# Reordered start-up, adaLN and FFN steps in the tensor engine's schedule, with weight loads, vector-engine consumers and the expert gather regrouped to match

A Trainium2 kernel in raw Bass, reviewed for correctness before it was run.

## The reference

~~~python
import jax, jax.numpy as jnp
from jax import lax
import numpy as np
D_MODEL = 1024
BATCH = 1
SEQ = 256
DEPTH = 2
DEC_BATCH = 8
DEC_SEQ = 1
PAST_LEN = 2048
PAGE_SIZE = 128
D_A = D_MODEL // 2
D_B = D_MODEL // 2
CONV_A = 3
CONV_B = 31
D_IN = 3 * D_A + 2 * D_B
POOL_WINDOWS = (2, 4, 8, 16)
N_POOL = len(POOL_WINDOWS)
POOL_GROUP = D_MODEL // N_POOL
POOL_CTX = max(POOL_WINDOWS) - 1
D_FF = 2816
N_EXPERTS = 8
TOP_K = 2
D_FF_EXPERT = 3584
MOE_BLOCK = 128
N_EVEN = (DEPTH + 1) // 2
N_ODD = DEPTH // 2
EPS = 1e-6
kernel_name = "hybrid_conv_pool_moe_adaln_step"
def rmsnorm(x, g):
    xf = x.astype(jnp.float32)
    y = xf * lax.rsqrt(jnp.mean(xf * xf, axis=-1, keepdims=True) + EPS)
    return (y * g.astype(jnp.float32)).astype(x.dtype)
def layernorm(x, g, b):
    xf = x.astype(jnp.float32)
    mu = jnp.mean(xf, axis=-1, keepdims=True)
    var = jnp.mean(jnp.square(xf - mu), axis=-1, keepdims=True)
    y = (xf - mu) * lax.rsqrt(var + EPS)
    return (y * g.astype(jnp.float32) + b.astype(jnp.float32)).astype(x.dtype)
def causal_depthwise_conv(u, buf, w):
    k = w.shape[0]
    upad = jnp.concatenate([buf.astype(u.dtype), u], axis=1)
    y = lax.conv_general_dilated(upad, w[:, None, :].astype(u.dtype), (1,), 'VALID',
                                 dimension_numbers=('NWC', 'WIO', 'NWC'),
                                 feature_group_count=u.shape[-1])
    return y, upad[:, upad.shape[1] - (k - 1):]
def conv_pair_mixer(h, buf_a, buf_b, w_in, w_conv_a, w_conv_b, b_conv_b, ln_g, ln_b, w_out):
    u = h @ w_in
    a_b, a_c, a_x, b_v, b_g = jnp.split(u, [D_A, 2 * D_A, 3 * D_A, 3 * D_A + D_B], axis=-1)
    ya, new_a = causal_depthwise_conv(a_c * a_x, buf_a, w_conv_a)
    ya = a_b * ya
    glu = b_v * jax.nn.sigmoid(b_g)
    yb, new_b = causal_depthwise_conv(glu, buf_b, w_conv_b)
    yb = jax.nn.silu(layernorm(yb + b_conv_b, ln_g, ln_b))
    y = jnp.concatenate([ya, yb], axis=-1) @ w_out
    return y, new_a, new_b
def pool_mixer(h, buf, start_pos, w_pool, scale):
    n, t, d = h.shape
    upad = jnp.concatenate([buf.astype(h.dtype), h], axis=1)
    cs = jnp.cumsum(upad.astype(jnp.float32), axis=1)
    cs = jnp.concatenate([jnp.zeros((n, 1, d), jnp.float32), cs], axis=1)
    pos = start_pos + jnp.arange(t)
    hf = h.astype(jnp.float32)
    off = POOL_CTX + 1
    groups = []
    for gi, win in enumerate(POOL_WINDOWS):
        sl = slice(gi * POOL_GROUP, (gi + 1) * POOL_GROUP)
        s = cs[:, off:off + t, sl] - cs[:, off - win:off - win + t, sl]
        cnt = jnp.minimum(pos + 1, win).astype(jnp.float32)[None, :, None]
        groups.append(s / cnt - hf[..., sl])
    diff = jnp.stack(groups, axis=2).astype(h.dtype)
    y = jnp.einsum('ntgc,gcd->ntgd', diff, w_pool).reshape(n, t, d)
    return y * scale, upad[:, upad.shape[1] - POOL_CTX:]
def swiglu(h, w_gate, w_up, w_down):
    return (jax.nn.silu(h @ w_gate) * (h @ w_up)) @ w_down
def moe_swiglu(h, w_router, b_router, w_gate, w_up, w_down):
    n, t, d = h.shape
    T = n * t
    xt = h.reshape(T, d)
    logits = xt.astype(jnp.float32) @ w_router.astype(jnp.float32) + b_router.astype(jnp.float32)
    probs = jax.nn.softmax(logits, axis=-1)
    top_p, top_e = lax.top_k(probs, TOP_K)
    top_p = top_p / jnp.sum(top_p, axis=-1, keepdims=True)
    flat_e = top_e.reshape(-1).astype(jnp.int32)
    flat_tok = jnp.repeat(jnp.arange(T, dtype=jnp.int32), TOP_K)
    flat_p = top_p.reshape(-1)
    order = jnp.argsort(flat_e, stable=True)
    se = flat_e[order]
    counts = jnp.zeros((N_EXPERTS,), jnp.int32).at[flat_e].add(1)
    padded = (counts + MOE_BLOCK - 1) // MOE_BLOCK * MOE_BLOCK
    pend = jnp.cumsum(padded)
    pstart = pend - padded
    ustart = jnp.cumsum(counts) - counts
    dest = pstart[se] + jnp.arange(T * TOP_K, dtype=jnp.int32) - ustart[se]
    n_blocks = -(-(T * TOP_K) // MOE_BLOCK) + N_EXPERTS
    n_slots = n_blocks * MOE_BLOCK
    slot_tok = jnp.full((n_slots,), T, jnp.int32).at[dest].set(flat_tok[order])
    slot_p = jnp.zeros((n_slots,), jnp.float32).at[dest].set(flat_p[order])
    block_e = jnp.minimum(jnp.searchsorted(pend, jnp.arange(n_blocks) * MOE_BLOCK, side='right'),
                          N_EXPERTS - 1).astype(jnp.int32)
    x_ext = jnp.concatenate([xt, jnp.zeros((1, d), xt.dtype)], axis=0)
    xs = x_ext[slot_tok].reshape(n_blocks, MOE_BLOCK, d)
    def expert_block(args):
        xb, e = args
        return swiglu(xb, w_gate[e], w_up[e], w_down[e])
    ys = lax.map(expert_block, (xs, block_e)).reshape(n_slots, d)
    out = jnp.zeros((T + 1, d), jnp.float32).at[slot_tok].add(ys.astype(jnp.float32) * slot_p[:, None])
    return out[:T].astype(h.dtype).reshape(n, t, d)
def _trunk(x, c, st_a, st_b, st_c, start_pos, p):
    new_a, new_b, new_c = [], [], []
    cs = jax.nn.silu(c)
    for i in range(DEPTH):
        j = i // 2
        mod = (cs @ p['w_ada'][i] + p['b_ada'][i])[:, None, :]
        sh_m, sc_m, g_m, sh_f, sc_f, g_f = jnp.split(mod, 6, axis=-1)
        h = rmsnorm(x, p['norm_mix'][i]) * (1 + sc_m) + sh_m
        if i % 2 == 0:
            y, na, nb = conv_pair_mixer(h, st_a[j], st_b[j], p['w_in'][j], p['w_conv_a'][j],
                                        p['w_conv_b'][j], p['b_conv_b'][j], p['ln_b_g'][j],
                                        p['ln_b_b'][j], p['w_out'][j])
            new_a.append(na)
            new_b.append(nb)
        else:
            y, nc = pool_mixer(h, st_c[j], start_pos, p['w_pool'][j], p['pool_scale'][j])
            new_c.append(nc)
        x = x + g_m * y
        h = rmsnorm(x, p['norm_ffn'][i]) * (1 + sc_f) + sh_f
        if i % 2 == 0:
            f = swiglu(h, p['w_ffn_gate'][j], p['w_ffn_up'][j], p['w_ffn_down'][j])
        else:
            f = moe_swiglu(h, p['w_router'][j], p['b_router'][j], p['w_exp_gate'][j],
                           p['w_exp_up'][j], p['w_exp_down'][j])
        x = x + g_f * f
    y = rmsnorm(x, p['norm_out'])
    return y, jnp.stack(new_a), jnp.stack(new_b), jnp.stack(new_c)
def setup_inputs(seed: int = 0) -> dict:
    key = jax.random.key(seed)
    ks = jax.random.split(key, 32)
    f32 = jnp.float32
    nrm = lambda k, s, sc: jax.random.normal(k, s, f32) * sc
    D = D_MODEL
    return {
        "x_prompt": nrm(ks[0], (BATCH, SEQ, D), 1.0),
        "x_sample": nrm(ks[1], (DEC_BATCH, DEC_SEQ, D), 1.0),
        "state_a": nrm(ks[2], (N_EVEN, DEC_BATCH, CONV_A - 1, D_A), 1.0),
        "state_b": nrm(ks[3], (N_EVEN, DEC_BATCH, CONV_B - 1, D_B), 0.5),
        "state_c": nrm(ks[4], (N_ODD, DEC_BATCH, POOL_CTX, D), 1.0),
        "c_prompt": nrm(ks[5], (BATCH, D), 1.0),
        "c_sample": nrm(ks[6], (DEC_BATCH, D), 1.0),
        "w_ada": nrm(ks[7], (DEPTH, D, 6 * D), 0.5 * D ** -0.5),
        "b_ada": nrm(ks[8], (DEPTH, 6 * D), 0.02),
        "norm_mix": 1.0 + nrm(ks[9], (DEPTH, D), 0.02),
        "norm_ffn": 1.0 + nrm(ks[10], (DEPTH, D), 0.02),
        "norm_out": 1.0 + nrm(ks[11], (D,), 0.02),
        "w_in": nrm(ks[12], (N_EVEN, D, D_IN), D ** -0.5),
        "w_conv_a": nrm(ks[13], (N_EVEN, CONV_A, D_A), CONV_A ** -0.5),
        "w_conv_b": nrm(ks[14], (N_EVEN, CONV_B, D_B), CONV_B ** -0.5),
        "b_conv_b": nrm(ks[15], (N_EVEN, D_B), 0.02),
        "ln_b_g": 1.0 + nrm(ks[16], (N_EVEN, D_B), 0.02),
        "ln_b_b": nrm(ks[17], (N_EVEN, D_B), 0.02),
        "w_out": nrm(ks[18], (N_EVEN, D_A + D_B, D), (D_A + D_B) ** -0.5),
        "w_ffn_gate": nrm(ks[19], (N_EVEN, D, D_FF), D ** -0.5),
        "w_ffn_up": nrm(ks[20], (N_EVEN, D, D_FF), D ** -0.5),
        "w_ffn_down": nrm(ks[21], (N_EVEN, D_FF, D), D_FF ** -0.5),
        "w_pool": nrm(ks[22], (N_ODD, N_POOL, POOL_GROUP, POOL_GROUP), POOL_GROUP ** -0.5),
        "pool_scale": 1.0 + nrm(ks[23], (N_ODD, D), 0.1),
        "w_router": nrm(ks[24], (N_ODD, D, N_EXPERTS), D ** -0.5),
        "b_router": nrm(ks[25], (N_ODD, N_EXPERTS), 0.01),
        "w_exp_gate": nrm(ks[26], (N_ODD, N_EXPERTS, D, D_FF_EXPERT), D ** -0.5),
        "w_exp_up": nrm(ks[27], (N_ODD, N_EXPERTS, D, D_FF_EXPERT), D ** -0.5),
        "w_exp_down": nrm(ks[28], (N_ODD, N_EXPERTS, D_FF_EXPERT, D), D_FF_EXPERT ** -0.5),
    }
def reference(x_prompt, x_sample, state_a, state_b, state_c, c_prompt, c_sample,
              w_ada, b_ada, norm_mix, norm_ffn, norm_out, w_in, w_conv_a, w_conv_b, b_conv_b,
              ln_b_g, ln_b_b, w_out, w_ffn_gate, w_ffn_up, w_ffn_down, w_pool, pool_scale,
              w_router, b_router, w_exp_gate, w_exp_up, w_exp_down):
    p = {
        'w_ada': w_ada, 'b_ada': b_ada, 'norm_mix': norm_mix, 'norm_ffn': norm_ffn,
        'norm_out': norm_out, 'w_in': w_in, 'w_conv_a': w_conv_a, 'w_conv_b': w_conv_b,
        'b_conv_b': b_conv_b, 'ln_b_g': ln_b_g, 'ln_b_b': ln_b_b, 'w_out': w_out,
        'w_ffn_gate': w_ffn_gate, 'w_ffn_up': w_ffn_up, 'w_ffn_down': w_ffn_down,
        'w_pool': w_pool, 'pool_scale': pool_scale, 'w_router': w_router, 'b_router': b_router,
        'w_exp_gate': w_exp_gate, 'w_exp_up': w_exp_up, 'w_exp_down': w_exp_down,
    }
    nb = x_prompt.shape[0]
    dt = x_prompt.dtype
    z_a = jnp.zeros((N_EVEN, nb, CONV_A - 1, D_A), dt)
    z_b = jnp.zeros((N_EVEN, nb, CONV_B - 1, D_B), dt)
    z_c = jnp.zeros((N_ODD, nb, POOL_CTX, D_MODEL), dt)
    y_prompt, pa, pb, pc = _trunk(x_prompt, c_prompt, z_a, z_b, z_c, 0, p)
    y_sample, sa, sb, sc = _trunk(x_sample, c_sample, state_a, state_b, state_c, PAST_LEN, p)
    return (y_prompt, y_sample, pa, sa, pb, sb, pc, sc)
_drawn_inputs = setup_inputs
def setup_inputs(seed=0):
    import zlib
    import numpy as np
    out = dict(_drawn_inputs(seed))
    spreads = {}
    factors = {'norm_out': 22.027,
     'b_conv_b': 8.0,
     'ln_b_g': 24.739,
     'ln_b_b': 27.187,
     'norm_ffn': 5.357,
     'pool_scale': 9.843,
     'b_router': 8.0}
    for name, (base, spread) in spreads.items():
        noise = np.random.default_rng([zlib.crc32(name.encode()), seed]).standard_normal(out[name].shape)
        drawn = base * np.exp(spread * noise) if base else spread * noise
        out[name] = __import__('jax').numpy.asarray(drawn.astype(out[name].dtype))
    for name, factor in factors.items():
        out[name] = (out[name] * factor).astype(out[name].dtype)
    return out
~~~

## The kernel before

This version passed the check below.

Parts that the change does not touch are left out, as marked.

~~~python
from contextlib import ExitStack
import concourse.bass as bass
from concourse import mybir
F32 = mybir.dt.float32
I32 = mybir.dt.int32
ALU = mybir.AluOpType
ACT = mybir.ActivationFunctionType
ENG = mybir.EngineType
AX_X = mybir.AxisListType.X
P = 128
D = 1024
DT = D // P
NP = 256
NS = 8
NT = NP + NS
NC = 1 + NS
DA = 512
CT = DA // P
KA, KB = 3, 31
WINDOWS = (2, 4, 8, 16)
CTX = max(WINDOWS) - 1
DFF = 2816
FT = DFF // P
NE = 8
DFE = 3584
EPS = 1e-6
ROOT_MEAN = D ** -0.5
UNIT = 2048
RING = 14
BLK = 512
KH = 2
NARROW, WIDE = 96, 160
GRP = 32
QUAD = 4
SPAN = DFE // QUAD
SPLIT = ((0, 512), (512, 384))
GMAX = WIDE // GRP
DQ = D // QUAD
DOWN_UNITS = DFE // (2 * P)
EXPERT_LOADS = 4 * DT + DOWN_UNITS
LOAD_SEMS = EXPERT_LOADS // 2
TILES = ((0, P), (P, P), (NP, NS))
IN_ORDER = (4, 3, 1, 2, 0)
FFN_STEPS = -(-DFF // BLK)
SUPER = 4 * BLK
SUPERS = 6 * D // SUPER
def ada_steps(layer, sb):
    return [("ada", layer, sb, k) for k in range(DT)] + [("turn", layer, sb)]
def schedule():
    steps = [("cond",), ("ada", 0, 0, 0), ("params",), ("ada", 0, 0, 1)]
    for i in range(4):
        steps += [("x", 2 * i), ("x", 2 * i + 1), ("ada", 0, 0, 2 + i)]
    steps += [("norm0",), ("ada", 0, 0, 6), ("states",), ("ada", 0, 0, 7), ("turn", 0, 0)]
    for i, blk in enumerate(IN_ORDER):
        steps.append(("in", blk))
        if i in (1, 3):
            steps += ada_steps(0, 1 + i // 2)
    steps += [("ln_sum",), ("out", 0, 0), ("ln_ssq",), ("out", 1, 0), ("out", 0, 1), ("out", 1, 1)]
    late = ada_steps(1, 0)
    steps += late[:4] + [("gate", 0), ("up", 0), ("new_ab",)] + late[4:6] + [("gate", 1), ("up", 1)] + late[6:]
    late = ada_steps(1, 1)
    for i in range(2, FFN_STEPS):
        steps += [("gate", i), ("up", i)] + late[3 * (i - 2):3 * (i - 1)]
    steps += [("state_c",), ("down", 0), ("down", 1)] + ada_steps(1, 2)
    return steps
def expert_loads():
    starts, at = [], 0
    for kind in ("gate0", "up0", "gate1", "up1", "down"):
        n = DOWN_UNITS if kind == "down" else DT
        size = UNIT if kind == "down" else QUAD * SPLIT[int(kind[-1])][1]
        for i in range(n):
            starts.append((kind, i, at, size))
            at += size
    assert at % (RING * UNIT) == 0 and len(starts) == EXPERT_LOADS
    return starts, at
LOADS, EXPERT_SPAN = expert_loads()
def loads_before(end):
    at = end - RING * UNIT
# ... lines 79 to 81 left out
def ffn_tiles(i):
    return range(4 * i, min(4 * i + 4, FT))
def weight_stream(w_ada, w_in, w_out, w_gate, w_up, w_down, w_pool):
    units = []
    def block(w, c0, cols=BLK):
        rows = w.shape[0] // P
        for k0 in range(0, rows, 4):
            kn = min(4, rows - k0)
            units.append((w[k0 * P:(k0 + kn) * P, c0:c0 + cols].rearrange("(k p) n -> p k n", p=P), kn, cols))
    for step in schedule():
        if step[0] == "ada":
            _, layer, sb, k = step
            units.append((w_ada[layer][k * P:(k + 1) * P, sb * SUPER:(sb + 1) * SUPER]
                          .rearrange("p (k n) -> p k n", k=4), 4, BLK))
        elif step[0] in ("in", "down"):
            block({"in": w_in, "down": w_down}[step[0]][0], step[1] * BLK)
        elif step[0] == "out":
            block(w_out[0][step[2] * DA:(step[2] + 1) * DA, :], step[1] * BLK)
        elif step[0] in ("gate", "up"):
            c0 = step[1] * BLK
            block((w_gate if step[0] == "gate" else w_up)[0], c0, min(BLK, DFF - c0))
    units.append((w_pool[0].rearrange("g (k p) n -> p (g k) n", p=P), 8, 256))
    return units
GATE_BANKS = {3: (0, 1, 2), 5: (0, 1, 2, 3, 4)}
UP_BANKS = (3, 4, 5)
TURN_BANKS = {3: ((6, 7, 6), (0, 1, 2)), 5: ((5, 6, 7, 5, 6), (0, 1, 2, 3, 4))}
OUT_BANKS = {3: (6, 7), 5: (5, 6, 7)}
PLACE_BANKS = ((3, 4, 5, 6), (7, 3, 4, 5))
OUT0_BANKS = (3, 4, 5, 0, 6, 7, 2, 1)
def step_of(g, groups):
    return 1 + GMAX - groups if g == groups - 1 else 1
def bank_uses():
    u = []
    turn = [0]
    def tiles(labels):
        for label in labels:
            u.append((label, turn[0] % 6))
            turn[0] += 1
    for step in schedule():
        if step[0] == "cond":
            u.append(("cond", 0))
        elif step[0] == "params":
            u.append(("params", 1))
        elif step[0] == "x":
            u.append((f"x{step[1]}", (2, 3, 4, 5, 0, 1, 2, 3)[step[1]]))
        elif step[0] == "states":
            u += [("state_b0", 4), ("state_b1", 5), ("state_a", 0)]
        elif step[0] == "norm0":
            u.append(("ssq0", 1))
        elif step[0] == "ada":
            if step[3] == 0:
                u.append((f"acc{step[1]}_{step[2]}", 7))
        elif step[0] == "turn":
            u.append((f"turn{step[1]}_{step[2]}", 6))
        elif step[0] == "in":
            tiles(f"in{step[1]}_{t}" for t in range(4))
        elif step[0] == "out" and step[2] == 0:
            u += [(f"out{4 * step[1] + t}", OUT0_BANKS[4 * step[1] + t]) for t in range(4)]
        elif step == ("out", 1, 1):
            u.append(("ssq1", 3))
            turn[0] = 4
        elif step[0] == "down":
            tiles(f"down{4 * step[1] + t}" for t in range(4))
            if step[1]:
                tiles(["ssq2"])
        elif step[0] in ("gate", "up"):
            tiles(f"{step[0]}{t}" for t in ffn_tiles(step[1]))
        elif step[0] in ("ln_sum", "ln_ssq"):
            u.append((step[0], 2 if step[0] == "ln_sum" else 1))
        elif step[0] == "new_ab":
            tiles(["new_a_prompt", "new_a_sample", "new_b_prompt", "new_b_sample"])
        elif step[0] == "state_c":
# ... lines 154 to 164 left out
def build(nc, x_prompt, x_sample, state_a, state_b, state_c, c_prompt, c_sample, w_ada, b_ada, norm_mix,
          norm_ffn, norm_out, w_in, w_conv_a, w_conv_b, b_conv_b, ln_b_g, ln_b_b, w_out, w_ffn_gate,
          w_ffn_up, w_ffn_down, w_pool, pool_scale, w_router, b_router, w_exp_gate, w_exp_up, w_exp_down,
          y_prompt, y_sample, new_a_prompt, new_a_sample, new_b_prompt, new_b_sample, new_c_prompt,
          new_c_sample):
# ... lines 170 to 173 left out
    with ExitStack() as ctx:
        def sb(name, shape, dt=F32):
            return ctx.enter_context(nc.sbuf_tensor(name, shape, dt))
        def sem(name):
            return ctx.enter_context(nc.semaphore(name))
        bank = [ctx.enter_context(nc.psum_tensor(f"bank{b}", [P, 512], F32)) for b in range(8)]
        filled = [sem(f"bank{b}_filled") for b in range(8)]
        emptied = [sem(f"bank{b}_emptied") for b in range(8)]
        ring = sb("ring", [P, RING, UNIT])
        ring_loaded = [sem(f"ring{s}_loaded") for s in range(RING)]
        expert_loaded = [sem(f"expert{s}_loaded") for s in range(LOAD_SEMS)]
        ring_used = sem("ring_used")
        ROWS = sb("ROWS", [P, 3072])
        HT = sb("HT", [P, DT * NT])
        BIG = sb("BIG", [P, FT * NT])
        MIX = sb("MIX", [P, 4224])
# ... lines 190 to 287 left out
        def on(name):
            if name not in s:
                s[name] = sem(name)
            return s[name]
# ... lines 292 to 300 left out
        def each_expert(eng, kind, tag, ps, head, body):
# ... lines 302 to 305 left out
            with nc.body(loop, valid_engines=[kind]):
# ... lines 307 to 311 left out
                eng.br_eq(wide, 1, on_true=f"{tag}_wide", on_false=f"{tag}_narrow")
            for name, groups in (("narrow", NARROW // GRP), ("wide", WIDE // GRP)):
                with nc.body(f"{tag}_{name}", valid_engines=[kind]):
                    if name == "wide":
# ... lines 316 to 326 left out
        def _(sp):
            sp.dma_start(c_rows[0:1, :], c_prompt).then_inc(on("c_loaded"), 16)
            sp.dma_start(c_rows[1:NC, :], c_sample).then_inc(on("c_loaded"), 16)
            def weights(n):
                src, kn, cols = units[n]
                if n >= RING:
                    sp.wait_ge(ring_used, n - RING + 1)
                dst = ring[:, (n + SLOT0) % RING, 0:kn * cols].rearrange("p (k n) -> p k n", k=kn)
                sp.dma_start(dst, src).then_inc(ring_loaded[n % RING], 16)
            weights(0)
            sp.dma_start(x_rows[:, 0:2, :], x_prompt[0].rearrange("(t p) d -> p t d", p=P)).then_inc(on("x_loaded"), 16)
            sp.dma_start(x_rows[0:NS, 2, :], x_sample[:, 0, :]).then_inc(on("x_loaded"), 16)
            weights(1)
            sp.dma_start(bada_rows[0:96, :], b_ada.rearrange("l (t p) -> (l t) p", p=P)).then_inc(on("vec_loaded"), 16)
            sp.dma_start(conv_b_rows[0:KB * CT, :], w_conv_b[0].rearrange("k (t p) -> (k t) p", p=P)).then_inc(on("vec_loaded"), 16)
            sp.dma_start(conv_a_rows[0:KA * CT, :], w_conv_a[0].rearrange("k (t p) -> (k t) p", p=P)).then_inc(on("vec_loaded"), 16)
            weights(2)
            at = 0
            for i, v in enumerate((norm_mix.rearrange("l (t p) -> (l t) p", p=P), norm_ffn.rearrange("l (t p) -> (l t) p", p=P),
                                   norm_out.rearrange("(t p) -> t p", p=P), b_conv_b[0].rearrange("(t p) -> t p", p=P),
                                   ln_b_g[0].rearrange("(t p) -> t p", p=P), ln_b_b[0].rearrange("(t p) -> t p", p=P),
                                   pool_scale[0].rearrange("(t p) -> t p", p=P))):
                n = v.shape[0]
                sp.dma_start(vec_rows[at:at + n, :], v).then_inc(on("vec_loaded"), 16)
                at += n
                if i == 3:
                    weights(3)
            weights(4)
            sp.dma_start(state_b_rows[0:120, :, :], state_b[0].rearrange("b k d -> (b k) d").rearrange("(s p) d -> p s d", p=120)).then_inc(on("states_loaded"), 16)
            sp.dma_start(state_a_rows[0:2 * NS, :], state_a[0].rearrange("b k d -> (b k) d")).then_inc(on("states_loaded"), 16)
            for n in range(5, UNITS0):
                weights(n)
            gate_v = w_exp_gate[0].rearrange("e (k p) (j c) -> e k p j c", p=P, j=QUAD)
            up_v = w_exp_up[0].rearrange("e (k p) (j c) -> e k p j c", p=P, j=QUAD)
            down_v = w_exp_down[0].rearrange("e (h j i p) d -> e i h p j d", h=2, j=2, p=P)
            ring_flat = ring[:].rearrange("p s n -> p (s n)")
            def expert_units(e, base):
                for n, (kind, i, start, size) in enumerate(LOADS):
                    at = start % (RING * UNIT)
                    if kind == "down":
                        src, parts = down_v[e, i // 2, i % 2], 2
                    else:
# ... lines 369 to 381 left out
        def _(pool):
# ... lines 383 to 406 left out
            for j in range(QUAD):
                link(g.iota(slot_i[j * GRP:(j + 1) * GRP, :], [[WIDE, 2], [GRP, GMAX]], base=0, channel_multiplier=1))
            link(g.iota(count_i[:], [[1, 16]], base=1, channel_multiplier=0))
            g.tensor_copy(slot_col[:].rearrange("p a b -> p (a b)"), slot_i[:])
# ... lines 411 to 434 left out
            pool.wait_ge(filled[plan["pool7"][0]], plan["pool7"][1])
            g.iota(slot_row.bitcast(I32), [[1, WIDE]], base=0, channel_multiplier=0).then_inc(on("slots_i"), 1)
            pool.wait_ge(on("slots_i"), 1)
            g.tensor_copy(slot_row, slot_row.bitcast(I32)).then_inc(on("slots_ready"), 1)
        @block.scalar
        def _(act):
# ... lines 441 to 454 left out
            act.wait_ge(on("consts_ready"), 1)
            empty("cond", a.activation(csT[:, :, 0:NC], wait_bank("cond")[:, 0:DT * NC].rearrange("p (t c) -> p t c", c=NC),
                                       ACT.Silu))
            act.dma_start(router[:], w_router[0].rearrange("(k p) e -> p k e", p=P)).then_inc(on("router_loaded"), 16)
# ... lines 459 to 551 left out
            def store_new_ab():
                for i, (label, rows, dst) in enumerate((
                        ("new_a_prompt", KA - 1, new_a_prompt[0, 0]), ("new_a_sample", NS, new_a_sample[0, :, KA - 2, :]),
                        ("new_b_prompt", KB - 1, new_b_prompt[0, 0]), ("new_b_sample", NS, new_b_sample[0, :, KB - 2, :]))):
# ... lines 556 to 560 left out
            for i in range(FFN_STEPS):
                for t in ffn_tiles(i):
                    empty(f"gate{t}", a.activation(hid0[:, t, :], wait_bank(f"gate{t}")[:, 0:NT], ACT.Silu))
                if i == 0:
                    store_new_ab()
# ... lines 566 to 577 left out
            ada_copy(1, 2)
            for i, (what, rows) in enumerate((("prompt", CTX), ("sample", NS))):
                for j in range(2):
                    label = f"new_c_{what}{j}"
# ... lines 582 to 588 left out
            squares(3)
            root_mean(3)
            shifts(3)
            act.wait_ge(on("rows_cleared"), 1)
            for t in range(3):
                n = TILES[t][1]
                label = f"rows{t}0"
                empty(label, a.activation(h_rows[0:n, t, 0:512], wait_bank(label)[0:n, :], ACT.Copy))
            landed("rows20")
            act.sem_inc(on("rows_even"), 1)
            act.wait_ge(on("centred_logits"), 1)
            a.activation(pr[:], lg[:], ACT.Exp).then_inc(on("exp_ready"), 1)
            act.wait_ge(on("flags_ready"), 1)
            passes = act.value_load(flag[0:1, 2 * NE + 1:2 * NE + 2], min_val=1, max_val=2)
            def take_batch(q):
                for b in range(3):
                    n = min(3, DT - 3 * b)
                    act.wait_ge(on("gathered"), q * 3 + (b + 1))
                    a.activation(xg[:, 3 * b:3 * b + n, :], bank[b][:, 0:n * WIDE].rearrange("p (t n) -> p t n", t=n),
                                 ACT.Copy).then_inc(on("xg_ready"), 1)
            def expert_scalar(q, groups):
                gate_banks = GATE_BANKS[groups]
                for s, (_, cols) in enumerate(SPLIT):
                    for g in range(groups):
                        act.wait_ge(on("gate_done"), q * 2 * GMAX + (s * GMAX + g + 1))
                        if s == 1:
                            act.wait_ge(on("turned_hid"), q * 2 * GMAX + (g + 1))
                        a.activation(sil[:, g, 0:cols], bank[gate_banks[g]][:, 0:cols],
                                     ACT.Silu).then_inc(on("silu_ready"), step_of(g, groups))
                act.wait_ge(on("out_done"), q + 1)
                for i, b in enumerate(OUT_BANKS[groups]):
                    if i == 1:
                        continue
                    n = min(2, groups - 2 * i)
                    ins = a.activation(out_rows[:, 2 * i:2 * i + n, :],
                                       bank[b][:, 0:n * DQ].rearrange("p (t n) -> p t n", t=n), ACT.Copy)
                ins.then_inc(on("out_rows_ready"), 1)
            take_batch(0)
# ... lines 627 to 633 left out
            for t in range(3):
                n = TILES[t][1]
                act.wait_ge(on("y_turned"), 2 * t + 1)
                a.activation(y_rows[0:n, t, 0:512], bank[2 * t][0:n, :], ACT.Copy).then_inc(on("y_copied_a"), 1)
                act.wait_ge(on("y_copied_a"), t + 1)
                act.wait_ge(on("y_copied_v"), t + 1)
# ... lines 640 to 645 left out
        def _(dve):
# ... lines 647 to 652 left out
            def wait_bank(label):
                b, n = plan[label]
                dve.wait_ge(filled[b], n)
                return bank[b]
            def empty(label, ins):
                ins.then_inc(emptied[plan[label][0]], 1)
            def landed(label):
                dve.wait_ge(emptied[plan[label][0]], plan[label][1])
            dve.sem_inc(on("x_updated"), DT)
            empty("params", v.tensor_copy(vec[:], wait_bank("params")[:, 0:292]))
            landed("params")
            for d in range(0, DT, 2):
                empty(f"x{d}", v.tensor_copy(xT[:, d, :], wait_bank(f"x{d}")[:, 0:NT]))
            landed("x6")
            dve.wait_ge(on("x_odd"), 1)
            dve.sem_inc(on("x0_ready"), 1)
            def make_gain(n, norm):
                v.scalar_tensor_tensor(gain[:, n], scale_of(n), 1.0, norm.unsqueeze(2).to_broadcast([P, DT, NC]),
                                       ALU.add, ALU.mult).then_inc(on("gain_ready"), 1)
                dve.wait_ge(on("gain_ready"), n + 1)
            def add_ada(layer, sb):
                n = SUPERS * layer + sb + 1
                label = f"turn{layer}_{sb}"
                here = slice(16 * sb, 16 * sb + 16)
                src = wait_bank(label)[:].rearrange("p (f j c) -> p j f c", f=4, j=4)[:, :, :, 0:NC]
# ... lines 678 to 703 left out
            root_mean(0)
            add_ada(0, 0)
            make_gain(0, v_mix[:, 0])
            scaled(0)
            dve.wait_ge(on("state_b_ready"), 1)
# ... lines 709 to 746 left out
                link(v.tensor_tensor(tmp_a, st_a[:], v_conv_a.unsqueeze(2).to_broadcast([P, CT, NS, KA]), ALU.mult))
                v.tensor_reduce(a_c[:, :, NP:NT], tmp_a, AX_X, ALU.add).then_inc(on("mixer_a_done"), 1)
            taps = 0
            for k in range(KB):
                for t in range(CT):
                    src = up_b[:, t, k:k + NP]
                    if k:
                        dve.wait_ge(on("tap_done"), taps - CT + 1)
                        ins = v.scalar_tensor_tensor(yb[:, t, 0:NP], src, v_conv_b[:, t, k:k + 1], yb[:, t, 0:NP],
                                                     ALU.mult, ALU.add)
                    else:
                        ins = v.tensor_scalar(yb[:, t, 0:NP], src, v_conv_b[:, t, 0:1], v_bconv[:, t:t + 1],
                                              ALU.mult, ALU.add)
                    ins.then_inc(on("tap_done"), 1)
                    taps += 1
                if k == 8:
                    add_ada(0, 1)
                elif k == 23:
                    mixer_a()
            dve.wait_ge(on("tap_done"), taps)
            dve.wait_ge(on("conv_b_samples"), 1)
            dve.sem_inc(on("conv_b_done"), 1)
            dve.wait_ge(on("tap_a_done"), KA * CT)
            dve.wait_ge(on("mixer_a_done"), 1)
            for t in range(CT):
                label = f"in0_{t}"
                empty(label, v.tensor_tensor(mixed[t], wait_bank(label)[:, 0:NT], a_c[:, t, :], ALU.mult))
            src = wait_bank("ln_sum")
            for t in range(CT):
                ins = v.scalar_tensor_tensor(yb[:, t, :], src[:, 0:NT], -1.0 / DA, yb[:, t, :], ALU.mult, ALU.add)
                if t < CT - 1:
                    ins.then_inc(on("centred"), 1)
            empty("ln_sum", ins)
            landed("ln_sum")
            dve.sem_inc(on("centred"), 1)
            dve.wait_ge(on("ln_rstd_ready"), 1)
            for t in range(CT):
                v.tensor_tensor(yb[:, t, :], yb[:, t, :], rstd[:], ALU.mult).then_inc(on("ln_scaled"), 1)
            add_ada(0, 2)
            make_gain(1, v_ffn[:, 0])
            block_residual("out", 1, gate_of(0))
            root_mean(1)
            scaled(1)
            for i in range(FFN_STEPS):
                for t in ffn_tiles(i):
                    label = f"up{t}"
                    src = wait_bank(label)
                    gb, gn = plan[f"gate{t}"]
                    dve.wait_ge(emptied[gb], gn)
                    empty(label, v.tensor_tensor(hid0[:, t, :], src[:, 0:NT], hid0[:, t, :], ALU.mult))
                if i == 1:
                    add_ada(1, 0)
                    make_gain(2, v_mix[:, 1])
            add_ada(1, 1)
            link(v.tensor_tensor(gate_s[:], gate_of(2), v_scale.unsqueeze(2).to_broadcast([P, DT, NC]), ALU.mult))
            block_residual("down", 2, gate_of(1))
            root_mean(2)
            link(v.memset(BIG[:, 0:2 * DT * (16 + NP)], 0.0))
            scaled(2)
            v.reciprocal(share[:], count[:])
            dve.wait_ge(on("h_ready"), 3 * DT)
            dve.wait_ge(on("hs_ready"), 3)
            v.tensor_copy(sumA[:, :, 16:17], hT[:, :, 0:1])
            link(v.tensor_tensor(sumA[:, :, 17:], hT[:, :, 1:NP], hT[:, :, 0:NP - 1], ALU.add))
            bufs = (sumA, sumB)
            for i, w in enumerate(WINDOWS[:-1]):
                src, dst = bufs[i % 2], bufs[(i + 1) % 2]
                d0 = 2 * (i + 1)
                link(v.tensor_tensor(dst[:, d0:, 16:], src[:, d0:, 16:], src[:, d0:, 16 - w:16 - w + NP], ALU.add))
            for i, w in enumerate(WINDOWS):
                src = bufs[i % 2][:, 2 * i:2 * i + 2, 16:]
                h = hT[:, 2 * i:2 * i + 2, :]
# ... lines 819 to 830 left out
            dve.wait_ge(on("diff_ready"), 4)
            add_ada(1, 2)
            make_gain(3, v_ffn[:, 1])
            block_residual("pool", 3, gate_s)
            root_mean(3)
# ... lines 836 to 900 left out
            def expert_vector(q, groups):
# ... lines 902 to 904 left out
                for s, (_, cols) in enumerate(SPLIT):
# ... lines 906 to 910 left out
                    for g in range(groups):
                        dve.wait_ge(on("turned_hid"), q * 2 * GMAX + (s * GMAX + g + 1))
                        v.tensor_copy(hidT[s][g], bank[turn_banks[s][g]][:, 0:cols]).then_inc(on("hidT_ready"),
                                                                                             step_of(g, groups))
                dve.wait_ge(on("out_done"), q + 1)
# ... lines 916 to 927 left out
            def expert_and_residual(q, e, groups):
                expert_vector(q, groups)
                for h in range(2):
                    for j in range(QUAD):
                        dve.wait_ge(on("scattered"), q * DT + (h * QUAD + j + 1))
                        residual(2 * j + h, bank[PLACE_BANKS[h][j]], gate_of(3)).then_inc(on("x_updated"), 1)
                dve.wait_ge(on("x_updated"), q * DT + 2 * DT)
                add_samples().then_inc(on("samples_added"), 1)
# ... lines 936 to 945 left out
            for t in range(3):
                n = TILES[t][1]
                dve.wait_ge(on("y_turned"), 2 * t + 2)
                v.tensor_copy(y_rows[0:n, t, 512:1024], bank[2 * t + 1][0:n, :]).then_inc(on("y_copied_v"), 1)
        @block.tensor
        def _(pe):
# ... lines 952 to 966 left out
            def frees(ins):
                if next_unit[0] > 1:
                    ins.then_inc(ring_used, 1)
            def turn(out, in_, rows):
                return t_.transpose(out, in_, ident[0:rows, 0:rows])
            def cond():
                pe.wait_ge(on("consts_ready"), 1)
                pe.wait_ge(on("c_loaded"), 2 * 16)
# ... lines 975 to 977 left out
                fill("cond", ins)
                pe.wait_ge(emptied[plan["cond"][0]], plan["cond"][1])
            def params():
                pe.wait_ge(on("vec_loaded"), 10 * 16)
                b = claim("params")
# ... lines 983 to 986 left out
            def x_tile(d):
# ... lines 988 to 992 left out
                fill(f"x{d}", ins)
            def states():
                pe.wait_ge(on("states_loaded"), 2 * 16)
                for j in range(2):
# ... lines 997 to 1013 left out
            def squares_sum(n, first, last):
# ... lines 1015 to 1020 left out
                if last == DT:
                    fill(f"ssq{n}", ins)
            def ada(layer, sb, k):
                label = f"acc{layer}_{sb}"
                b = claim(label) if k == 0 else bank[plan[label][0]]
# ... lines 1026 to 1086 left out
            def down_sums(f):
                if f in (1, 2):
                    squares_sum(2, 2 * f - 2, 2 * f)
            def new_ab():
                pe.wait_ge(on("up_a_ready"), 1)
                pe.wait_ge(on("up_b_ready"), 1)
# ... lines 1093 to 1099 left out
            for step in schedule():
# ... lines 1101 to 1133 left out
                elif kind == "state_c":
                    pe.wait_ge(on("state_c_loaded"), 16)
                    for j in range(2):
                        b = claim(f"state_c{j}")
                        for t in range(4):
                            ins = turn(b[:, t * 120:(t + 1) * 120],
                                       state_c_rows[0:120, (4 * j + t) * P:(4 * j + t + 1) * P], 120)
                        fill(f"state_c{j}", ins)
# ... lines 1142 to 1171 left out
            b = claim("logits")
            for t, (c0, n) in enumerate(TILES):
                for k in range(DT):
                    ins = t_.matmul(b[0:n, t * NE:(t + 1) * NE], hT[:, k, c0:c0 + n], router[:, k, :],
                                    start=(t == 0 and k == 0), stop=(k == DT - 1), skip_group_check=True)
            fill("logits", ins)
            for t, (c0, n) in enumerate(TILES):
                for h in range(2):
                    label = f"rows{t}{h}"
# ... lines 1181 to 1196 left out
            pe.wait_ge(on("pm_ready"), 1)
            b = claim("turned")
            for t, (c0, n) in enumerate(TILES):
                ins = turn(b[0:2 * NE, c0:c0 + n], pm[0:n, t, :], n)
            fill("turned", ins)
            pe.wait_ge(on("pmT_ready"), 1)
            for kind, r0 in (("pos", 0), ("wgt", NE)):
                for e in range(NE):
                    label = f"{kind}{e}"
                    b = claim(label)
                    fill(label, t_.matmul(b[:, 0:NT], ident[0:2 * NE, r0 + e:r0 + e + 1].to_broadcast([2 * NE, P]),
                                          pmT[:], start=True, stop=True))
            def gather(q, b, frees_last=False):
                if b == 0:
                    pe.wait_ge(on("pick_ready"), q + 1)
                for i in range(min(3, DT - 3 * b)):
                    d = 3 * b + i
                    for t in range(3):
                        ins = t_.matmul(bank[b][:, i * WIDE:(i + 1) * WIDE], h_rows[:, t, d * P:(d + 1) * P],
                                        pick[:, t, :], start=(i == 0 and t == 0), stop=(t == 2), skip_group_check=True)
                        if frees_last and i == 0 and t == 0:
                            ins.then_inc(ring_used, 1)
                ins.then_inc(on("gathered"), 1)
            pe.wait_ge(on("rows_even"), 1)
            for bk in range(8):
                pe.wait_ge(emptied[bk], bank_total[bk])
            for b in range(3):
                gather(0, b)
            pe.wait_ge(on("flags_ready"), 1)
            passes = pe.value_load(flag[0:1, 2 * NE + 1:2 * NE + 2], min_val=1, max_val=2)
            ring_flat = ring[:].rearrange("p s n -> p (s n)")
            def expert_tensor(q, groups):
# ... lines 1229 to 1238 left out
                def turn_hid(s, g):
                    pe.wait_ge(on("hid_ready"), q * 2 * GMAX + (s * GMAX + g + 1))
                    b = bank[turn_banks[s][g]]
                    if s == 0 and turn_banks[0].index(turn_banks[0][g]) < g:
                        pe.wait_ge(on("hidT_ready"), q * 2 * GMAX + (turn_banks[0].index(turn_banks[0][g]) + 1))
# ... lines 1244 to 1246 left out
                def bank_free(kind, s, g):
                    if (kind, s) == ("gate", 0):
                        if g < 3:
                            pe.wait_ge(on("xg_ready"), q * 3 + (g + 1))
                        elif g == 3:
                            pe.wait_ge(on("x_updated"), q * DT + DT)
                    elif kind == "up" and groups * GRP != NARROW:
                        pe.wait_ge(on("silu_ready"), q * 2 * GMAX + (s * GMAX + g + 1))
                    elif (kind, s) == ("up", 0):
                        if g == 0:
                            pe.wait_ge(on("x_updated"), q * DT + DT)
                    elif kind == "up":
                        pe.wait_ge(on("hid_ready"), q * 2 * GMAX + (g + 1))
                    elif groups * GRP != NARROW:
# ... lines 1261 to 1263 left out
                first_turns = len(set(turn_banks[0]))
                for s, (_, cols) in enumerate(SPLIT):
                    for kind, banks in (("gate", gate_banks), ("up", up_banks)):
                        for k in range(DT):
                            n, w = load(QUAD)
                            for g in range(groups):
                                if k == 0:
                                    bank_free(kind, s, g)
                                for j in range(QUAD):
                                    ins = t_.matmul(bank[banks[g]][j * GRP:(j + 1) * GRP, 0:cols],
                                                    xg[:, k, g * GRP:(g + 1) * GRP], w[:, j, :],
                                                    start=(k == 0), stop=(k == DT - 1))
                                    if n and g == 0 and j == 0:
                                        ins.then_inc(ring_used, 1)
                                if k == DT - 1:
                                    ins.then_inc(on(f"{kind}_done"), step_of(g, groups))
                            if (kind, s) == ("gate", 1) and k == 3:
                                for g in range(first_turns):
                                    turn_hid(0, g)
                            if (kind, s) == ("gate", 1) and k == 4:
                                for g in range(first_turns, groups):
                                    turn_hid(0, g)
                pe.wait_ge(on("hidT_ready"), q * 2 * GMAX + GMAX)
                for u in range(DOWN_UNITS):
# ... lines 1288 to 1294 left out
                    for jj in range(2):
                        c0 = (i - 4 * s) * P + (2 * (u % 2) + jj) * GRP
                        for g in range(groups):
                            b = bank[OUT_BANKS[groups][g // 2]]
                            for j in range(QUAD):
                                ins = t_.matmul(b[j * GRP:(j + 1) * GRP, (g % 2) * DQ:(g % 2 + 1) * DQ],
# ... lines 1301 to 1304 left out
                                    ins.then_inc(ring_used, 1)
                ins.then_inc(on("out_done"), 1)
                gather(q + 1, 0, frees_last=True)
                pe.wait_ge(on("place_ready"), q * GMAX + GMAX)
                pe.wait_ge(on("out_rows_ready"), q * 2 + 2)
                for h in range(2):
                    for g in range(groups):
                        for j in range(QUAD):
                            if h and g == 0 and j:
                                pe.wait_ge(on("x_updated"), q * DT + (DT + j))
                            ins = t_.matmul(bank[PLACE_BANKS[h][j]][:, 0:NT],
                                            out_rows[j * GRP:(j + 1) * GRP, g, h * P:(h + 1) * P],
                                            place[j * GRP:(j + 1) * GRP, g, :], start=(g == 0), stop=(g == groups - 1))
                            if g == groups - 1:
                                ins.then_inc(on("scattered"), 1)
                    if h == 0:
                        gather(q + 1, 1)
                        gather(q + 1, 2)
            with pe.Fori(0, passes) as ps:
                each_expert(pe, ENG.PE, "pe", ps, lambda q, e: None, lambda q, e, groups: expert_tensor(q, groups))
            pe.wait_ge(on("sq_ready"), 5 * DT)
            for d in range(DT):
                ins = t_.matmul(bank[0][:, 0:NT], ones[:], sq[:, d, :], start=(d == 0), stop=(d == DT - 1))
            ins.then_inc(on("ssq_final"), 1)
            pe.wait_ge(on("y_ready"), DT)
            for t, (c0, n) in enumerate(TILES):
                for h in range(2):
                    for k in range(4):
                        ins = t_.transpose(bank[2 * t + h][0:n, k * P:(k + 1) * P], hT[:, 4 * h + k, c0:c0 + n], ident[:])
                    ins.then_inc(on("y_turned"), 1)
_INS = ['x_prompt', 'x_sample', 'state_a', 'state_b', 'state_c', 'c_prompt', 'c_sample', 'w_ada', 'b_ada', 'norm_mix',
        'norm_ffn', 'norm_out', 'w_in', 'w_conv_a', 'w_conv_b', 'b_conv_b', 'ln_b_g', 'ln_b_b', 'w_out', 'w_ffn_gate',
        'w_ffn_up', 'w_ffn_down', 'w_pool', 'pool_scale', 'w_router', 'b_router', 'w_exp_gate', 'w_exp_up',
        'w_exp_down']
_OUTS = [(1, 256, 1024), (8, 1, 1024), (1, 1, 2, 512), (1, 8, 2, 512), (1, 1, 30, 512), (1, 8, 30, 512),
         (1, 1, 15, 1024), (1, 8, 15, 1024)]
def kernel(**inputs):
# ... lines 1342 to 1347 left out
    for name in _INS:
        a = _np.ascontiguousarray(inputs[name])
        arrays[f"in_{name}_dram"] = a
        args.append(nc.dram_tensor(f"in_{name}_dram", a.shape, _mybir.dt.from_np(a.dtype), kind="ExternalInput").ap())
    for i, shape in enumerate(_OUTS):
        args.append(nc.dram_tensor(f"out_{i}_dram", shape, _mybir.dt.float32, kind="ExternalOutput").ap())
# ... lines 1354 to 1357 left out
~~~

## The change

The change hides start-up and modulation latency. The prompt and sample transposes move ahead of the parameter transposes, so the tensor engine works on `x` while the small vectors are still loading. Four of the six `turn` steps, those of (0,1), (0,2), (1,0) and (1,1), are each placed after another block of matmuls, so that the scalar engine's copy of the accumulator is finished when it is needed; three of the vector engine's `add_ada` calls move to suit. The expert gather is split 3, 2, 3 through `PIECES`, and its last piece follows the second half of the placement matmuls.

~~~diff
--- before.py
+++ after.py
@@ -46,22 +46,26 @@
 SUPERS = 6 * D // SUPER
 def ada_steps(layer, sb):
     return [("ada", layer, sb, k) for k in range(DT)] + [("turn", layer, sb)]
 def schedule():
-    steps = [("cond",), ("ada", 0, 0, 0), ("params",), ("ada", 0, 0, 1)]
-    for i in range(4):
-        steps += [("x", 2 * i), ("x", 2 * i + 1), ("ada", 0, 0, 2 + i)]
-    steps += [("norm0",), ("ada", 0, 0, 6), ("states",), ("ada", 0, 0, 7), ("turn", 0, 0)]
+    steps = [("cond",), ("ada", 0, 0, 0), ("x", 0), ("x", 1), ("x", 2), ("x", 3), ("ada", 0, 0, 1), ("x", 4), ("x", 5),
+             ("x", 6), ("x", 7), ("ada", 0, 0, 2), ("params",), ("ada", 0, 0, 3), ("ada", 0, 0, 4), ("norm0",),
+             ("ada", 0, 0, 5), ("states",), ("ada", 0, 0, 6), ("ada", 0, 0, 7), ("turn", 0, 0)]
     for i, blk in enumerate(IN_ORDER):
         steps.append(("in", blk))
         if i in (1, 3):
-            steps += ada_steps(0, 1 + i // 2)
+            late = ada_steps(0, 1 + i // 2)
+            steps += late[:DT]
+        elif i in (2, 4):
+            steps.append(late[DT])
     steps += [("ln_sum",), ("out", 0, 0), ("ln_ssq",), ("out", 1, 0), ("out", 0, 1), ("out", 1, 1)]
     late = ada_steps(1, 0)
-    steps += late[:4] + [("gate", 0), ("up", 0), ("new_ab",)] + late[4:6] + [("gate", 1), ("up", 1)] + late[6:]
-    late = ada_steps(1, 1)
+    steps += late[:4] + [("gate", 0), ("up", 0), ("new_ab",)] + late[4:6] + [("gate", 1), ("up", 1)] + late[6:8]
+    late = late[8:] + ada_steps(1, 1)
     for i in range(2, FFN_STEPS):
-        steps += [("gate", i), ("up", i)] + late[3 * (i - 2):3 * (i - 1)]
+        steps += [("gate", i)] + late[:1] + [("up", i)] + late[1:3]
+        late = late[3:]
+    assert not late
     steps += [("state_c",), ("down", 0), ("down", 1)] + ada_steps(1, 2)
     return steps
 def expert_loads():
     starts, at = [], 0
@@ -105,8 +109,9 @@
 GATE_BANKS = {3: (0, 1, 2), 5: (0, 1, 2, 3, 4)}
 UP_BANKS = (3, 4, 5)
 TURN_BANKS = {3: ((6, 7, 6), (0, 1, 2)), 5: ((5, 6, 7, 5, 6), (0, 1, 2, 3, 4))}
 OUT_BANKS = {3: (6, 7), 5: (5, 6, 7)}
+PIECES = ((0, 3), (3, 5), (5, 8))
 PLACE_BANKS = ((3, 4, 5, 6), (7, 3, 4, 5))
 OUT0_BANKS = (3, 4, 5, 0, 6, 7, 2, 1)
 def step_of(g, groups):
     return 1 + GMAX - groups if g == groups - 1 else 1
@@ -339,19 +344,18 @@
             weights(1)
             sp.dma_start(bada_rows[0:96, :], b_ada.rearrange("l (t p) -> (l t) p", p=P)).then_inc(on("vec_loaded"), 16)
             sp.dma_start(conv_b_rows[0:KB * CT, :], w_conv_b[0].rearrange("k (t p) -> (k t) p", p=P)).then_inc(on("vec_loaded"), 16)
             sp.dma_start(conv_a_rows[0:KA * CT, :], w_conv_a[0].rearrange("k (t p) -> (k t) p", p=P)).then_inc(on("vec_loaded"), 16)
-            weights(2)
             at = 0
-            for i, v in enumerate((norm_mix.rearrange("l (t p) -> (l t) p", p=P), norm_ffn.rearrange("l (t p) -> (l t) p", p=P),
-                                   norm_out.rearrange("(t p) -> t p", p=P), b_conv_b[0].rearrange("(t p) -> t p", p=P),
-                                   ln_b_g[0].rearrange("(t p) -> t p", p=P), ln_b_b[0].rearrange("(t p) -> t p", p=P),
-                                   pool_scale[0].rearrange("(t p) -> t p", p=P))):
+            for v in (norm_mix.rearrange("l (t p) -> (l t) p", p=P), norm_ffn.rearrange("l (t p) -> (l t) p", p=P),
+                      norm_out.rearrange("(t p) -> t p", p=P), b_conv_b[0].rearrange("(t p) -> t p", p=P),
+                      ln_b_g[0].rearrange("(t p) -> t p", p=P), ln_b_b[0].rearrange("(t p) -> t p", p=P),
+                      pool_scale[0].rearrange("(t p) -> t p", p=P)):
                 n = v.shape[0]
                 sp.dma_start(vec_rows[at:at + n, :], v).then_inc(on("vec_loaded"), 16)
                 at += n
-                if i == 3:
-                    weights(3)
+            weights(2)
+            weights(3)
             weights(4)
             sp.dma_start(state_b_rows[0:120, :, :], state_b[0].rearrange("b k d -> (b k) d").rearrange("(s p) d -> p s d", p=120)).then_inc(on("states_loaded"), 16)
             sp.dma_start(state_a_rows[0:2 * NS, :], state_a[0].rearrange("b k d -> (b k) d")).then_inc(on("states_loaded"), 16)
             for n in range(5, UNITS0):
@@ -600,12 +604,12 @@
             a.activation(pr[:], lg[:], ACT.Exp).then_inc(on("exp_ready"), 1)
             act.wait_ge(on("flags_ready"), 1)
             passes = act.value_load(flag[0:1, 2 * NE + 1:2 * NE + 2], min_val=1, max_val=2)
             def take_batch(q):
-                for b in range(3):
-                    n = min(3, DT - 3 * b)
+                for b, (d0, d1) in enumerate(PIECES):
+                    n = d1 - d0
                     act.wait_ge(on("gathered"), q * 3 + (b + 1))
-                    a.activation(xg[:, 3 * b:3 * b + n, :], bank[b][:, 0:n * WIDE].rearrange("p (t n) -> p t n", t=n),
+                    a.activation(xg[:, d0:d1, :], bank[b][:, 0:n * WIDE].rearrange("p (t n) -> p t n", t=n),
                                  ACT.Copy).then_inc(on("xg_ready"), 1)
             def expert_scalar(q, groups):
                 gate_banks = GATE_BANKS[groups]
                 for s, (_, cols) in enumerate(SPLIT):
@@ -758,9 +762,9 @@
                         ins = v.tensor_scalar(yb[:, t, 0:NP], src, v_conv_b[:, t, 0:1], v_bconv[:, t:t + 1],
                                               ALU.mult, ALU.add)
                     ins.then_inc(on("tap_done"), 1)
                     taps += 1
-                if k == 8:
+                if k == 14:
                     add_ada(0, 1)
                 elif k == 23:
                     mixer_a()
             dve.wait_ge(on("tap_done"), taps)
@@ -770,8 +774,10 @@
             dve.wait_ge(on("mixer_a_done"), 1)
             for t in range(CT):
                 label = f"in0_{t}"
                 empty(label, v.tensor_tensor(mixed[t], wait_bank(label)[:, 0:NT], a_c[:, t, :], ALU.mult))
+            add_ada(0, 2)
+            make_gain(1, v_ffn[:, 0])
             src = wait_bank("ln_sum")
             for t in range(CT):
                 ins = v.scalar_tensor_tensor(yb[:, t, :], src[:, 0:NT], -1.0 / DA, yb[:, t, :], ALU.mult, ALU.add)
                 if t < CT - 1:
@@ -781,10 +787,8 @@
             dve.sem_inc(on("centred"), 1)
             dve.wait_ge(on("ln_rstd_ready"), 1)
             for t in range(CT):
                 v.tensor_tensor(yb[:, t, :], yb[:, t, :], rstd[:], ALU.mult).then_inc(on("ln_scaled"), 1)
-            add_ada(0, 2)
-            make_gain(1, v_ffn[:, 0])
             block_residual("out", 1, gate_of(0))
             root_mean(1)
             scaled(1)
             for i in range(FFN_STEPS):
@@ -793,9 +797,9 @@
                     src = wait_bank(label)
                     gb, gn = plan[f"gate{t}"]
                     dve.wait_ge(emptied[gb], gn)
                     empty(label, v.tensor_tensor(hid0[:, t, :], src[:, 0:NT], hid0[:, t, :], ALU.mult))
-                if i == 1:
+                if i == 2:
                     add_ada(1, 0)
                     make_gain(2, v_mix[:, 1])
             add_ada(1, 1)
             link(v.tensor_tensor(gate_s[:], gate_of(2), v_scale.unsqueeze(2).to_broadcast([P, DT, NC]), ALU.mult))
@@ -1208,10 +1212,9 @@
                                           pmT[:], start=True, stop=True))
             def gather(q, b, frees_last=False):
                 if b == 0:
                     pe.wait_ge(on("pick_ready"), q + 1)
-                for i in range(min(3, DT - 3 * b)):
-                    d = 3 * b + i
+                for i, d in enumerate(range(*PIECES[b])):
                     for t in range(3):
                         ins = t_.matmul(bank[b][:, i * WIDE:(i + 1) * WIDE], h_rows[:, t, d * P:(d + 1) * P],
                                         pick[:, t, :], start=(i == 0 and t == 0), stop=(t == 2), skip_group_check=True)
                         if frees_last and i == 0 and t == 0:
@@ -1316,11 +1319,9 @@
                                             out_rows[j * GRP:(j + 1) * GRP, g, h * P:(h + 1) * P],
                                             place[j * GRP:(j + 1) * GRP, g, :], start=(g == 0), stop=(g == groups - 1))
                             if g == groups - 1:
                                 ins.then_inc(on("scattered"), 1)
-                    if h == 0:
-                        gather(q + 1, 1)
-                        gather(q + 1, 2)
+                    gather(q + 1, 1 + h)
             with pe.Fori(0, passes) as ps:
                 each_expert(pe, ENG.PE, "pe", ps, lambda q, e: None, lambda q, e, groups: expert_tensor(q, groups))
             pe.wait_ge(on("sq_ready"), 5 * DT)
             for d in range(DT):
~~~

## The check

The check is the build for the chip, then a run in the instruction-level simulator with its race detector on. The run must end, and the outputs must be finite and agree with the reference within bounds. The ways it can end:

A. it passes
B. a data race: two accesses to the same memory (SBUF, PSUM or DRAM) that nothing orders, a PSUM bank conflict among them
C. a semaphore race: a wait that different increments can meet, or an increment or clear that is not ordered with a wait and can change what the wait sees
D. deadlock or hang: instructions wait on each other for ever, whether the build finds the cycle, the simulator stops, or the run times out
E. NaN or inf turns up in an output or on the way
F. wrong values: finite, but they differ from the reference by more than the check allows
G. a read of memory that was never written or still holds another tile's data, or an access out of bounds
H. the build refuses the kernel: no space, an operand or instruction that the hardware rules do not allow, or a check of the builder such as low-precision accumulation
I. the chip stops the program with an error

## The review, before the run

The main risk is order between engines. The tensor engine and the bank plan both follow `schedule()`, but the vector engine, and the scalar engine in part, empty the banks in hand-written order. Each moved step must therefore be checked against its consumer.

**Start-up (least trusted).** The new tensor order is cond, ada 0, x0 to x3, ada 1, x4 to x7, ada 2, params. The `x` tiles use banks `(2, 3, 4, 5, 0, 1, 2, 3)` and params uses bank 1. Only x5 uses bank 1 earlier, so `plan["params"]` changes from (1, 1) to (1, 2). x6 is the second use of bank 2, so its claim needs `emptied[2] >= 1`, which means x0 must have been copied out.

The vector engine copies x0, in `for d in range(0, DT, 2)`. That loop still stands after `empty("params", v.tensor_copy(vec[:], wait_bank("params")[:, 0:292]))` and `landed("params")`. No hunk touches these lines. The hunk offsets agree: both -600/+604 and -758/+762 are +4, so nothing between them changed.

In numbers:
- The vector engine waits first for `filled[1] >= 2`.
- The tensor engine fills x0 to x5. x4 needs only cond emptied from bank 0, and x5 is the first use of bank 1. `filled[1]` is then 1.
- At x6 the tensor engine waits for `emptied[2] >= 1`. Only the vector engine's x0 copy gives that increment.
- params comes after x6 and x7, so `filled[1]` never reaches 2.

The cycle is closed. The scalar engine can empty x1, x3 and x5, but it does not own x0 or x6. In the old order params was transposed before any `x` tile, so the vector order matched. The body of `claim` is not shown. The closing waits on `bank_total` and the `emptied` counts used throughout imply that it waits for the bank's previous use. Without that wait, x6 would overwrite an unread x0 instead.

**Load order.** `vec_loaded` still gets 3 + 7 = 10 transfers against `10 * 16`. Weights 2 and 3 only move later in the sync queue. Units are still numbered by `schedule()`, so ring slots match. Safe.

**adaLN turns.** `turn(0,1)` moves after the fourth block issued counting from i=0 to i=2, that is after `("in", 1)`. Its consumer moves from tap 8 to tap 14. `turn(0,2)` follows `in0` and precedes `ln_sum`. The vector engine now runs `add_ada(0, 2)` after the in0 products and before `ln_sum`, so the two agree. The scalar order there is not shown, which leaves a little doubt.

**FFN steps.** `FFN_STEPS` is 6. `late` holds 1 + 9 = 10 steps, and four iterations take 3, 3, 3 and 1, so `assert not late` holds. `turn(1,0)` lies between gate 2 and up 2, and `add_ada(1, 0)` runs after i == 2. `turn(1,1)` lies before up 5, and its add runs after the loop. Consistent.

**Gather.** `PIECES` covers d = 0 to 7 once. Its widths are 480, 320 and 480 fp32 columns, all within a 512-column bank. `take_batch` and `gather` use the same table, and `gathered` still rises by 3 per trip. `gather(q + 1, 1 + h)` keeps the order 1, 2. Placement uses banks 3 to 7, so moving the bank 2 gather later does not collide.

**Numerics and uninitialised reads.** The arithmetic, shapes and dtypes are unchanged, and no new read precedes its write.

Chances: A 4%, B 2%, C 1%, D 90%, E 0.5%, F 1%, G 0.5%, H 1%, I 0%.

Forecast: D.

## The result

The version deadlocked.

~~~text
DeadlockException: Deadlock detected!
simulate(): machine quiescent with 35 timeline(s) still parked — deadlock:
  core 0 I-1477: parked on SemWait { wait: SyncWait { sync_type: semaphore, id: 101, ant_name: Some("bank1_filled"), wait_mode: sem_ge_imm, wait_value: Some(2), wait_reg: None }, receive_overhead_ns: 7 }
  core 0 I-1479: parked on DeviceAcquire { device: Engine { engine: DVE, component: WAIT_STAGE }, role: OTHER, parts: DeviceParts { mask: 65535, mode: 0 } }
  core 0 I-2717: parked on DeviceAcquire { device: Engine { engine: PE, component: WAIT_STAGE }, role: OTHER, parts: DeviceParts { mask: 65535, mode: 0 } }
  core 0 I-2717: parked on SemWait { wait: SyncWait { sync_type: semaphore, id: 110, ant_name: Some("bank2_emptied"), wait_mode: sem_ge_imm, wait_value: Some(1), wait_reg: None }, receive_overhead_ns: 29 }
  core 0 I-2718: parked on DeviceAcquire { device: Engine { engine: PE, component: WAIT_STAGE }, role: OTHER, parts: DeviceParts { mask: 65535, mode: 0 } }
  core 0 I-2719: parked on DeviceAcquire { device: Engine { engine: PE, component: WAIT_STAGE }, role: OTHER, parts: DeviceParts { mask: 65535, mode: 0 } }
  core 0 I-2721: parked on DeviceAcquire { device: Engine { engine: PE, component: WAIT_STAGE }, role: OTHER, parts: DeviceParts { mask: 65535, mode: 0 } }
  core 0 I-2722: parked on DeviceAcquire { device: Engine { engine: PE, component: WAIT_STAGE }, role: OTHER, parts: DeviceParts { mask: 65535, mode: 0 } }
  core 0 I-2723: parked on DeviceAcquire { device: Engine { engine: PE, component: WAIT_STAGE }, role: OTHER, parts: DeviceParts { mask: 65535, mode: 0 } }
  core 0 I-2725: parked on DeviceAcquire { device: Engine { engine: PE, component: WAIT_STAGE }, role: OTHER, parts: DeviceParts { mask: 65535, mode: 0 } }
  core 0 I-2726: parked on DeviceAcquire { device: Engine { engine: PE, component: WAIT_STAGE }, role: OTHER, parts: DeviceParts { mask: 65535, mode: 0 } }
  core 0 I-85: parked on SemWait { wait: SyncWait { sync_type: semaphore, id: 153, ant_name: Some("ring_used"), wait_mode: sem_ge_imm, wait_value: Some(2), wait_reg: None }, receive_overhead_ns: 0 }
  core 0 I-898: parked on SemWait { wait: SyncWait { sync_type: semaphore, id: 162, ant_name: Some("gain_ready"), wait_mode: sem_ge_imm, wait_value: Some(1), wait_reg: None }, receive_overhead_ns: 8 }
  core 0 I-953: parked on SemWait { wait: SyncWait { sync_type: semaphore, id: 103, ant_name: Some("bank3_filled"), wait_mode: sem_ge_imm, wait_value: Some(2), wait_reg: None }, receive_overhead_ns: 8 }
~~~

## The repair

A later version passed the same check. Against the failing version:

~~~diff
--- before.py
+++ after.py
@@ -657,25 +657,25 @@
             def wait_bank(label):
                 b, n = plan[label]
                 dve.wait_ge(filled[b], n)
                 return bank[b]
             def empty(label, ins):
                 ins.then_inc(emptied[plan[label][0]], 1)
             def landed(label):
                 dve.wait_ge(emptied[plan[label][0]], plan[label][1])
             dve.sem_inc(on("x_updated"), DT)
-            empty("params", v.tensor_copy(vec[:], wait_bank("params")[:, 0:292]))
-            landed("params")
             for d in range(0, DT, 2):
                 empty(f"x{d}", v.tensor_copy(xT[:, d, :], wait_bank(f"x{d}")[:, 0:NT]))
             landed("x6")
             dve.wait_ge(on("x_odd"), 1)
             dve.sem_inc(on("x0_ready"), 1)
+            empty("params", v.tensor_copy(vec[:], wait_bank("params")[:, 0:292]))
+            landed("params")
             def make_gain(n, norm):
                 v.scalar_tensor_tensor(gain[:, n], scale_of(n), 1.0, norm.unsqueeze(2).to_broadcast([P, DT, NC]),
                                        ALU.add, ALU.mult).then_inc(on("gain_ready"), 1)
                 dve.wait_ge(on("gain_ready"), n + 1)
             def add_ada(layer, sb):
                 n = SUPERS * layer + sb + 1
                 label = f"turn{layer}_{sb}"
                 here = slice(16 * sb, 16 * sb + 16)
                 src = wait_bank(label)[:].rearrange("p (f j c) -> p j f c", f=4, j=4)[:, :, :, 0:NC]
~~~

## Which parts matter

Each of these was run through the same check:

- only the part of the repair at lines 666 to 667 (from `empty("params", v.tensor_copy(vec[:], wait_bank("params")[:, 0:292]))`) of the failing version: deadlocked, as before
- only the part of the repair at lines 673 to 673 (from `def make_gain(n, norm):`) of the failing version: deadlocked, as before

## Why

**The fault.** `schedule()` now places all eight `("x", …)` steps before `("params",)`. The vector engine's hand-written order was left as it was, with these lines ahead of its `x` copies:

`empty("params", v.tensor_copy(vec[:], wait_bank("params")[:, 0:292]))`
`landed("params")`

The `for d in range(0, DT, 2)` loop that copies x0, x2, x4 and x6 stands after them.

**Bank counts.** The `x` tiles take banks `(2, 3, 4, 5, 0, 1, 2, 3)` and params takes bank 1. In the old schedule params was the first use of bank 1, so its wait value was 1. Now x5 uses bank 1 first, and params is the second use. `dve.wait_ge(filled[b], n)` therefore asks for 2. The message shows this wait: `bank1_filled`, `wait_value: Some(2)`, I-1477.

**Order of events.**
- The tensor engine's stream is cond, ada 0, x0 to x3, ada 1, x4 to x7, ada 2, params.
- x6 is the second use of bank 2, so it waits until x0 has been copied out. The message shows this as `bank2_emptied`, `wait_value: Some(1)`, on I-2717, with later PE instructions queued behind it.
- The increment for x0 comes from the vector engine's copy, which stands behind the params wait.
- The fill for params comes from the tensor engine, and it stands behind x6.

The vector engine waits for a fill that stands behind x6, and x6 waits for a copy that stands behind that same wait. `filled[1]` stops at 1, from x5.

**Other parked lines.** `bank3_filled` at 2 fits a reader of x7, the second tile in bank 3. `ring_used` at 2 is `sp.wait_ge(ring_used, n - RING + 1)` with n = 15, and it fits an ada 2 that never runs. `gain_ready` at 1 is raised by `make_gain(0, v_mix[:, 0])`, which the vector engine reaches only later. These are consequences. The message does not name the engines behind them, and the code that issues the first and third is left out.

**The repair.** It moves the two params lines from before the `x` loop to after `dve.sem_inc(on("x0_ready"), 1)`. The vector engine then takes x0, x2, x4 and x6 as the tensor engine fills them, and x6 can claim bank 2. The tensor engine then reaches params, and the wait for 2 is met. This is a cure, since the order of consumption again follows the order of production. `landed("params")` still precedes the definition of `make_gain`, so the vector engine's later reads of `vec` come after the copy.

Both halves are needed, and the part runs decide this.
- With the lines only added at the later place, the early params wait remains, so the cycle remains. That run deadlocked.
- With the lines only removed, nothing in the shown code empties params. ssq0, the next use of bank 1, would then wait for a second `emptied[1]` that never comes. That run also deadlocked, but its message is not printed, so the ssq0 account is an inference.

Neither half of the repair is idle; single lines were not run alone. The turn moves, the FFN interleave, the weight order and `PIECES` are untouched and passed with it, so they did not cause this failure.

**Not settled.** The body of `claim` is left out, though the parked `bank2_emptied` wait shows what it does. A repair in `schedule()` instead, with `("params",)` put back before the `x` steps, would also restore agreement. It was not run.

## On a chip

It would hang on a chip too: each of the two engines waits for a count that, at that point, only the other can supply, from an instruction behind its own wait. This rests on the code and on the Trainium skill's "Debugging Trainium Hangs" page, which lists unsatisfiable semaphore waits as a cause of hangs; no run on a chip is shown.

## The review in hindsight

The review named the cause, the letter and both ends of the cycle. The deciding step was to count bank 1 and bank 2 through the new schedule and set that beside the unchanged vector order: params becomes (1, 2), x6 needs `emptied[2] >= 1`, and "Only the vector engine's x0 copy gives that increment." Both numbers appear in the tool's message. Its inference that `claim` waits for the bank's previous use was right as well.

It has a real slip, without effect on the forecast. It says `turn(0,1)` comes "after the fourth block issued counting from i=0 to i=2". With `IN_ORDER = (4, 3, 1, 2, 0)`, i=2 is the third block issued, although ("in", 1) is named correctly. The other areas it called safe passed unchanged in the repaired version.

## What to carry to other kernels

When a shared schedule is reordered, list for every engine the order in which it consumes the same buffers, including orders written by hand outside the schedule. Recount each bank's uses: a step moved later may become the second use of its bank, and a step moved earlier may need a bank that a consumer has not yet reached. Then look for a pair where the consumer's first wait is on something produced after a step that needs that consumer's next copy. A fix that moves a consumer needs both the removal and the insertion; here either half alone still deadlocked.
